# A change to a kernel

A Trainium2 kernel in raw Bass for eight cores. Each change is traced through the code before it is run; then its result is given, and at the end why.

## The inputs

From the reference program:

~~~python
D_MODEL = 1024
BATCH = 1
SEQ = 512
DEPTH = 2
Q_BLOCK = 128
SB_HEADS = 8
SB_HEAD_DIM = 64
MLA_HEADS = 8
MLA_NOPE_DIM = 64
MLA_ROPE_DIM = 32
MLA_V_DIM = 64
MLA_Q_RANK = 768
MLA_KV_RANK = 256
ROPE_THETA = 10000.0
CONV_WIDTH = D_MODEL
CONV_K = 3
D_FF = 2816
LN_EPS = 1e-5
RMS_EPS = 1e-6
DEEPNORM_ALPHA = (2 * DEPTH) ** 0.25
DEEPNORM_BETA = (8 * DEPTH) ** -0.25
N_EVEN = (DEPTH + 1) // 2
N_ODD = DEPTH // 2
SB_WIDTH = SB_HEADS * SB_HEAD_DIM
MLA_WIDTH = MLA_HEADS * MLA_V_DIM
MIX_IN_SPLITS = (SB_WIDTH, 2 * SB_WIDTH, 3 * SB_WIDTH,
                 3 * SB_WIDTH + MLA_Q_RANK, 3 * SB_WIDTH + MLA_Q_RANK + MLA_KV_RANK)
MIX_IN_WIDTH = 3 * SB_WIDTH + MLA_Q_RANK + MLA_KV_RANK + MLA_ROPE_DIM
kernel_name = "hybrid_stickbreak_mla_shortconv_macaron"
_drawn_inputs = setup_inputs
def setup_inputs(seed: int = 0) -> dict:
    key = jax.random.key(seed)
    ks = jax.random.split(key, 16)
    n = lambda k, shape: jax.random.normal(k, shape, jnp.float32)
    mix_out_in = SB_WIDTH + MLA_WIDTH
    return {
        "x": n(ks[0], (BATCH, SEQ, D_MODEL)),
        "ln_g": 1.0 + 0.02 * n(ks[1], (DEPTH, 3, D_MODEL)),
        "ln_b": 0.02 * n(ks[2], (DEPTH, 3, D_MODEL)),
        "ffn_w_gate": _dense(ks[3], (DEPTH, 2, D_MODEL, D_FF), D_MODEL),
        "ffn_w_up": _dense(ks[4], (DEPTH, 2, D_MODEL, D_FF), D_MODEL),
        "ffn_w_down": _dense(ks[5], (DEPTH, 2, D_FF, D_MODEL), D_FF, DEEPNORM_BETA),
        "mix_w_in": _dense(ks[6], (N_EVEN, D_MODEL, MIX_IN_WIDTH), D_MODEL),
        "mla_q_norm_g": 1.0 + 0.02 * n(ks[7], (N_EVEN, MLA_Q_RANK)),
        "mla_w_uq": _dense(ks[8], (N_EVEN, MLA_Q_RANK, MLA_HEADS * (MLA_NOPE_DIM + MLA_ROPE_DIM)), MLA_Q_RANK),
        "mla_kv_norm_g": 1.0 + 0.02 * n(ks[9], (N_EVEN, MLA_KV_RANK)),
        "mla_w_ukv": _dense(ks[10], (N_EVEN, MLA_KV_RANK, MLA_HEADS * (MLA_NOPE_DIM + MLA_V_DIM)), MLA_KV_RANK),
        "mix_w_out": _dense(ks[11], (N_EVEN, mix_out_in, D_MODEL), mix_out_in, DEEPNORM_BETA),
        "conv_w_in": _dense(ks[12], (N_ODD, D_MODEL, 3 * CONV_WIDTH), D_MODEL),
        "conv_w": _dense(ks[13], (N_ODD, CONV_K, CONV_WIDTH), CONV_K),
        "conv_w_out": _dense(ks[14], (N_ODD, CONV_WIDTH, D_MODEL), CONV_WIDTH, DEEPNORM_BETA),
    }
def setup_inputs(seed=0):
    import zlib
    import numpy as np
    out = dict(_drawn_inputs(seed))
    spreads = {}
    factors = {'mla_q_norm_g': 8.0, 'mla_kv_norm_g': 8.0}
    for name, (base, spread) in spreads.items():
        noise = np.random.default_rng([zlib.crc32(name.encode()), seed]).standard_normal(out[name].shape)
        drawn = base * np.exp(spread * noise) if base else spread * noise
        out[name] = __import__('jax').numpy.asarray(drawn.astype(out[name].dtype))
    for name, factor in factors.items():
        out[name] = (out[name] * factor).astype(out[name].dtype)
    return out
~~~

## The kernel

This version passes the check below. Parts that the changes do not touch are left out, as marked.

~~~python
from contextlib import ExitStack
import numpy as np
import concourse.bass as bass
from concourse import mybir
F32 = mybir.dt.float32
F32R = mybir.dt.float32r
ALU = mybir.AluOpType
ACT = mybir.ActivationFunctionType
AX = mybir.AxisListType
CORES = 8
P = 128
S = 512
# ... lines 13 to 15 left out
TT = S // P
# ... lines 17 to 40 left out
GROUP = HEADS // 2
GW = GROUP * R
# ... lines 43 to 96 left out
C_MIXER = C_HALO_FIRST + R + -(P + R) % 8
C_TRI, C_ONES, C_OWN_ROWS, C_REST_COLS, C_TRI_OWN = (C_MIXER + P * n for n in range(5))
# ... lines 99 to 102 left out
C_COLS = C_ROPE + TT * ROPE
# ... lines 104 to 130 left out
POOL_LO = [U_CQ + 3, U_QSB + 1]
def build_trunk(nc, x, stream, ln_g, ln_b, q_norm_g, kv_norm_g, taps_in, consts, out):
    with ExitStack() as ctx:
        at = [16512]
        def place(name, shape, dt, offset=None):
            size = int(np.prod(shape[1:])) * 4
            if offset is None:
                offset = at[0]
                at[0] += size + -size % 32
            return nc.alloc_sbuf_tensor_at(name, shape, dt, offset=offset)
        def sem(name):
            return ctx.enter_context(nc.semaphore(name))
        w_at = at[0]
        w_hi = [place(f"w_hi{s}", [P, UNIT], F32R) for s in range(SLOTS)]
        w_lo = [place(f"w_lo{s}", [P, UNIT], F32R) for s in range(SLOTS)]
        raw_at = at[0]
        raw = [place(f"raw{s}", [P, UNIT], F32) for s in range(SLOTS)]
        a_lo = [place(f"a_lo{s}", [P, 4, K4, P], F32R, raw_at + 4 * UNIT * s) for s in range(SLOTS)]
        left7_hi = [place(f"left7_hi{a}", [P, 7, K4, P], F32R, w_at + 7 * 2048 * a) for a in range(2)]
        sums_at = w_at + 2 * 7 * 2048
        sums = [place(f"sums{a}", [P, 4, K4, P], F32, sums_at + 4 * UNIT * a) for a in range(2)]
        sums_lo = [place(f"sums_lo{a}", [P, 4, K4, P], F32R, sums_at + 4 * UNIT * a) for a in range(2)]
        cst_at = at[0]
        cst = place("cst", [P, C_COLS], F32)
        qg = place("qg", [P, Q_RANK], F32)
        kvg = place("kvg", [P, KV_RANK], F32)
        taps = place("taps", [P, 3, KT], F32)
        gb_at = at[0]
        gb = place("gb", [P, 2, D], F32)
        stats = place("stats", [P, 2, 6], F32)
        mean_var = place("mean_var", [P, 2], F32)
        veps = place("veps", [P, 1], F32)
        rstd = place("rstd", [P, 1], F32)
        half_neg = place("half_neg", [P, 1], F32)
        sq_sum = place("sq_sum", [P, 1 + TT], F32)
        mean_sq = place("mean_sq", [P, 1 + TT], F32)
        rms = place("rms", [P, 1 + TT], F32)
        neg_max = place("neg_max", [P, HEADS], F32)
        p_sum = place("p_sum", [P, HEADS], F32)
        z0 = at[0]
        xT_hi = place("xT_hi", [P, KT, S], F32R)
        xT_lo = place("xT_lo", [P, KT, S], F32R)
        xn = place("xn", [P, TT, D], F32)
        h = place("h", [P, FT, S], F32)
        left_at = at[0]
        h_up = place("h_up", [P, 2, S], F32, left_at)
        more_left_at = left_at + 8448
        tail_at = more_left_at + 4 * UNIT
        KB = 1024
        left_hi = [place(f"left_hi{n}", [P, 2, S], F32R, left_at + at_n) for n, at_n in enumerate((14 * KB, 0))]
        left_lo = [place(f"left_lo{n}", [P, 2, S], F32R, left_at + at_n) for n, at_n in enumerate((18 * KB, 4 * KB))]
        block_at_x = {"B11": z0, "B21": z0 + 8 * KB, "T1": z0 + 16 * KB, "T2": z0 + 24 * KB, "B22": z0 + 32 * KB,
                      "T3": z0 + 40 * KB, "B12": z0 + 84 * KB, "T4": left_at + 4 * KB}
        xb_hi = {b: place(f"{b}_hi", [P, K4, TOK], F32R, o) for b, o in block_at_x.items()}
        xb_lo = {b: place(f"{b}_lo", [P, K4, TOK], F32R, o + 4 * KB) for b, o in block_at_x.items()}
        xb_full = {b: place(f"{b}_full", [P, K4, TOK], F32, block_at_x[b] + 4 * KB) for b in ("T1", "T2", "T3", "T4")}
        xb_full.update({b: place(f"{b}_full", [P, K4, TOK], F32, o) for b, o in (("B11", z0 + 76 * KB),
                                                                              ("B21", z0 + 80 * KB))})
        down0_hi = place("down0_hi", [P, UNIT], F32R, z0)
        down0_lo = place("down0_lo", [P, UNIT], F32R, z0 + 8 * KB)
        spare_at = z0 + 36 * KB
        cq_nat = place("cq_nat", [P, Q_RANK], F32, spare_at)
        qsb_nat = place("qsb_nat", [P, SB_W], F32, spare_at + 3 * KB)
        q_nat = place("q_nat", [P, HEADS, MQ], F32, spare_at + 5 * KB)
        rot = [place(f"rot{n}", [P, HEADS * ROT], F32, spare_at + 8 * KB + 512 * n) for n in range(4)]
        qT_sb = place("qT_sb", [P, GROUP, PW], F32, spare_at + 10 * KB)
        block_at = z0 + 52 * KB
        kT_sb = place("kT_sb", [P, GROUP, S], F32, block_at)
        v_sb = place("v_sb", [P, TT, SB_W], F32, block_at + 8 * KB)
        kT_mla = place("kT_mla", [P, HEADS, S], F32, block_at + 16 * KB)
        v_mla = place("v_mla", [P, TT, SB_W], F32, block_at + 32 * KB)
        qT_mla = place("qT_mla", [P, HEADS, R], F32, spare_at + 12 * KB + 64)
        ckv_nat = place("ckv_nat", [P, TT, CKV], F32, tail_at)
        ckvT_hi = place("ckvT_hi", [P, KVK, S], F32R, gb_at)
        ckvT_lo = place("ckvT_lo", [P, KVK, S], F32R, gb_at + 4 * KB)
        sticks = [place("stick0", [P, TT, GW], F32, tail_at), place("stick1", [P, TT, GW], F32, z0)]
        sbw = [place(f"sbw{g}", [P, TT, GW], F32, z0 + 4224 * (1 + g)) for g in range(2)]
        prob = [place(f"prob{n}", [P, S], F32, at_n) for n, at_n in
# ... lines 209 to 214 stand in the diff
        mixT_lo = place("mixT_lo", [P, KT, R], F32R, left_at + 2112)
        hT_hi = [place(f"hT_hi{n}", [P, 2, R], F32R, left_at + 4224 + 544 * n) for n in range(2)]
        hT_lo = [place(f"hT_lo{n}", [P, 2, R], F32R, left_at + 5312 + 544 * n) for n in range(2)]
        cqT_hi = place("cqT_hi", [P, QK, R], F32R, left_at + 10624)
        cqT_lo = place("cqT_lo", [P, QK, R], F32R, left_at + 12224)
        h_nat = [place(f"h_nat{n}", [P, CHUNK], F32, tail_at + KB * n) for n in range(2)]
        g_nat = place("g_nat", [P, CHUNK], F32, tail_at + 2 * KB)
        u_nat = place("u_nat", [P, SB_W], F32, tail_at)
        c_nat = place("c_nat", [P, SB_W], F32, tail_at + 2 * KB)
        conv_tap = place("conv_tap", [P, GROUP, OWN], F32, tail_at + 2 * KB)
        b_nat = place("b_nat", [P, SB_W], F32, tail_at + 4 * KB)
        conv_acc = place("conv_acc", [P, GROUP, OWN], F32, tail_at + 6 * KB)
        xo_own = place("xo_own", [P, KT, OWN], F32, left_at)
        mix_own = place("mix_own", [P, KT, OWN], F32, left_at + 4224)
        hT_own = [place(f"hT_own{n}", [P, 2, OWN], F32, left_at + 4224 + 512 * n) for n in range(2)]
        y_high = place("y_high", [P, HALF], F32, tail_at)
        raw += [place(f"raw_block{n}", [P, UNIT], F32, block_at + 8 * KB * n) for n in range(BLOCKS)]
        raw += [place(f"raw_more{n}", [P, UNIT], F32, more_at[n]) for n in range(MORE)]
        raw += [place(f"raw_freed{n}", [P, UNIT], F32, w_at + 8 * KB * (n % 2 * SLOTS + n // 2)) for n in range(2 * SLOTS)]
        ps = ctx.enter_context(nc.psum_tensor("ps", [P, 8, 512], F32))
        ps_flat = ps[:].rearrange("p b n -> p (b n)")
        ident = cst[:, C_IDENT:C_IDENT + P]
        keep = cst[:, C_KEEP:C_KEEP + TT * R].rearrange("p (t q) -> p t q", t=TT)
        penalty = cst[:, C_PEN:C_PEN + TT * R].rearrange("p (t q) -> p t q", t=TT)
        causal = cst[0:R, C_CAUSAL:C_CAUSAL + S]
        rope = cst[:, C_ROPE:C_ROPE + TT * ROPE].rearrange("p (t n) -> p t n", t=TT)
        halo_first = cst[0:R, C_HALO_FIRST:C_HALO_FIRST + R]
        x_in = [sem(f"x_in{t}") for t in range(TT)]
        ident_in = sem("ident_in")
        consts_in = sem("consts_in")
        gains_in = sem("gains_in")
        first_in = [sem(f"first_in{n}") for n in range(2)]
        raw_full = [sem(f"raw_full{s}") for s in range(RAW_SLOTS)]
        gb_full = sem("gb_full")
        out_stored = sem("out_stored")
        w_hi_done = sem("w_hi_done")
        w_lo_done = sem("w_lo_done")
        pool_lo_done = sem("pool_lo_done")
        unit_done = sem("unit_done")
        y_done = sem("y_done")
        a_hi_done = sem("a_hi_done")
        a_lo_done = sem("a_lo_done")
        sums_ready = sem("sums_ready")
        product_done = sem("product_done")
        part_kept = sem("part_kept")
        corner_done = sem("corner_done")
        xb_hi_done = sem("xb_hi_done")
        xb_copied = sem("xb_copied")
        xb_ready = sem("xb_ready")
        t_made = sem("t_made")
        turned = sem("turned")
        xT_hi_done = sem("xT_hi_done")
        xT_ready = sem("xT_ready")
        var_ready = sem("var_ready")
        rstd_ready = sem("rstd_ready")
        x_done = sem("x_done")
        pool_ready = sem("pool_ready")
        dve_step = sem("dve_step")
        act_step = sem("act_step")
        silu_done = sem("silu_done")
        h_done = sem("h_done")
        left_hi_done = sem("left_hi_done")
        left_ready = sem("left_ready")
        cq_squared = sem("cq_squared")
        ckv_squared = sem("ckv_squared")
        mean_ready = sem("mean_ready")
        rms_ready = sem("rms_ready")
        cq_ready = sem("cq_ready")
        cq_turned = sem("cq_turned")
        cqT_hi_done = sem("cqT_hi_done")
        cqT_ready = sem("cqT_ready")
        qsb_copied = sem("qsb_copied")
        qsb_turned = sem("qsb_turned")
        q_cleared = sem("q_cleared")
        qsb_ready = sem("qsb_ready")
        ckv_ready = sem("ckv_ready")
        ckv_turned = sem("ckv_turned")
        ckvT_hi_done = sem("ckvT_hi_done")
        ckvT_ready = sem("ckvT_ready")
        kr_placed = sem("kr_placed")
        qn_copied = sem("qn_copied")
        qr_ready = sem("qr_ready")
        q_turned = sem("q_turned")
        qT_ready = sem("qT_ready")
        ksb_done = sem("ksb_done")
        ksb_act = sem("ksb_act")
        ksb_dve = sem("ksb_dve")
        vsb_done = sem("vsb_done")
        vsb_act = sem("vsb_act")
        vsb_dve = sem("vsb_dve")
        kn_done = sem("kn_done")
        kn_act = sem("kn_act")
        kn_dve = sem("kn_dve")
        mv_done = sem("mv_done")
        mv_act = sem("mv_act")
        mv_dve = sem("mv_dve")
# ... lines 311 to 316 stand in the diff
        sb_pv_done = sem("sb_pv_done")
        s_done = sem("s_done")
        max_ready = sem("max_ready")
        exp_done = sem("exp_done")
        p_ready = sem("p_ready")
        p_turned = sem("p_turned")
        pT_copied = sem("pT_copied")
        mla_pv_done = sem("mla_pv_done")
        mix_hi_done = sem("mix_hi_done")
        mix_ready = sem("mix_ready")
        g_done = sem("g_done")
        ho_done = sem("ho_done")
        ho_turned = sem("ho_turned")
        hT_hi_done = sem("hT_hi_done")
        hT_ready = sem("hT_ready")
        c_copied = sem("c_copied")
        b_copied = sem("b_copied")
        u_done = sem("u_done")
        ub_turned = sem("ub_turned")
        y_high_copied = sem("y_high_copied")
        def done(u):
            if u in STAGE_LAST:
                n = STAGE_LAST.index(u)
                return y_done, 2 * TT + 2 * n
            return unit_done, u + 1 - sum(last < u for last in STAGE_LAST)
        def lo_done(u):
            if u in POOL_LO:
                return pool_lo_done, POOL_LO.index(u) + 1
            return w_lo_done, u + 1 - sum(v < u for v in POOL_LO)
        def split_places(u):
            return (down0_hi, down0_lo) if u == U_DOWN else (w_hi[u % SLOTS], w_lo[u % SLOTS])
        def blocks4(u):
            return raw[RAW_SLOT[u]][:].rearrange("p (b k n) -> p b k n", b=4, k=K4)
        def tile_of(u, f):
            return h[:, u + f, :] if u % 2 == 0 else h_up[:, f, :]
        def words(u, parts):
            if u == U_DOWN:
                return [w[:].rearrange("p (k n) -> p k n", k=parts) for w in (down0_hi, down0_lo)]
            return [w[u % SLOTS][:, 0:WIDTH[u]].rearrange("p (k n) -> p k n", k=parts) for w in (w_hi, w_lo)]
        OWN_FFNS = (U_FFN2, U_FFN3, U_FFN4)
        Y_BANKS = {1: (2, 3), 2: (4, 5), 3: (4, 5), 4: (4, 5), 5: (4, 5)}
        TURN_BANK = 6
        SPARE_BANK = 0
        UKV_BANKS = (2, 3)
        KSB_BANKS, VSB_BANKS = (3, 7, 4, 5), (4, 5)
        MLA_S_BANKS, MLA_T_BANKS, MLA_PV_BANKS = (0, 1), (6, 7), (2, 3)
        SB_PV_BANKS = (0, 1)
        CONV_TURN_BANKS = ((3, 6), (7, 0))
        ROWS = {1: R, 2: R, 3: R, 4: OWN, 5: OWN}
        block = ctx.enter_context(nc.Block())
        @block.sync
        def _(sp):
            room = {U_OUT: done(U_UQ + 2), U_OUT + 1: (q_turned, 1), U_OUT + 3: (s_done, GROUP),
                    U_FFN2 + 3: (s_done, HEADS), U_FFN2 + 4: (mla_pv_done, GROUP), U_FFN2 + 5: done(U_VSB + 1),
                    U_FFN2 + 6: done(U_VSB + 1), U_FFN2 + 9: (z_done, 2), U_FFN2 + 10: (z_done, 2),
                    U_FFN2 + 12: (logw_ready, 2), U_FFN2 + 13: (sb_pv_done, 2), U_FFN2 + 14: (sb_pv_done, 2),
                    U_FFN2 + 15: (sb_pv_done, 2)}
            def load_unit(u):
                s = RAW_SLOT[u]
                before = [v for v in range(u) if RAW_SLOT[v] == s]
                if before:
                    sp.wait_ge(*(lo_done(before[-1]) if U_DOWN <= before[-1] < U_COUT else done(before[-1])))
                elif s >= FREED0:
                    sp.wait_ge(*done(split_last((s - FREED0) // 2)))
                elif U_BLOCKS <= u < U_BLOCKS + BLOCKS:
                    sp.wait_ge(left_ready, 2 * (u - U_BLOCKS) + 3)
                if u in room:
                    sp.wait_ge(*room[u])
                sp.dma_start(raw[s][:, 0:WIDTH[u]], stream[u, :, 0:WIDTH[u]]).then_inc(raw_full[s], 16)
            def load_x(t):
                sp.dma_start(xn[:, t, :], x[t * P:(t + 1) * P, :]).then_inc(x_in[t], 16)
            sp.dma_start(ident, consts[:, C_IDENT:C_IDENT + P]).then_inc(ident_in, 16)
            for half, (cut, part) in enumerate(zip(FIRST_CUTS, first_in)):
                for t in (2 * half, 2 * half + 1):
                    load_x(t)
                sp.dma_start(raw[0][:, cut], stream[0, :, cut]).then_inc(part, 16)
            load_unit(1)
            load_unit(2)
            sp.dma_start(cst[:, P:C_COLS], consts[:, P:C_COLS]).then_inc(consts_in, 16)
# ... lines 396 to 408 left out
        def _(pe):
# ... lines 410 to 419 left out
            def wait_raw(u, parts):
                pe.wait_ge(raw_full[RAW_SLOT[u]], 16 * RAW_FILL[u])
                return raw[RAW_SLOT[u]][:].rearrange("p (k n) -> p k n", k=parts)
# ... lines 423 to 515 left out
            for u in range(U_DOWN, U_CQ - 2):
# ... lines 517 to 521 left out
                for n, (t, half) in enumerate(order):
# ... lines 523 to 662 left out
                if n == 1:
                    pe.wait_ge(ksb_dve, 1)
                for i in range(TT):
                    mm = pe.transpose(ps[:, MLA_T_BANKS[n % 2], i * R:(i + 1) * R],
                                      prob[n % 4][0:R, i * P:(i + 1) * P], ident[0:R, 0:R])
                mm.then_inc(p_turned, 1)
            def mla_mix(m):
                pe.wait_ge(pT_copied, PAIR * (m + 1))
                if m == 0:
                    pe.wait_ge(mv_act, 2)
                    pe.wait_ge(mv_dve, 2)
                for i in range(TT):
                    mm = pe.matmul(ps[:, MLA_PV_BANKS[m // PAIR], m % PAIR * PW:(m % PAIR + 1) * PW], v_mla[:, i, m * P:(m + 1) * P],
                                   pT[m % 2][:, i, :, :], start=i == 0, stop=i == TT - 1)
                mm.then_inc(mla_pv_done, 1)
            wait_unit(U_KSB)
            keys(0, 0)
            pe.wait_ge(ckv_ready, TT + 1)
            for t in range(TT):
                cut = slice(t * P, (t + 1) * P)
                for k in range(KVK):
                    pe.transpose(ps[:, 4 + k, cut], ckv_nat[:, t, k * P:(k + 1) * P], ident)
                mm = pe.transpose(ps[0:MQ, 6, cut], ckv_nat[:, t, CKV - MQ:CKV], ident)
            mm.then_inc(ckv_turned, 1)
            wait_unit(U_KSB + 1)
            keys(0, 1)
            keys(1, 0)
            keys(1, 1)
            pe.wait_ge(qn_copied, 1)
            pe.wait_ge(qr_ready, 1)
            for n in range(HEADS):
                mm = pe.transpose(ps[0:MQ, n // GROUP, (n % GROUP) * R:(n % GROUP + 1) * R], q_nat[0:R, n, :],
                                  ident[0:R, 0:R])
            mm.then_inc(q_turned, 1)
            pe.wait_ge(qsb_ready, 2)
            pe.wait_ge(ksb_act, 1)
            pe.wait_ge(ckvT_ready, 1)
            wait_unit(U_UKV)
            for m in range(GROUP):
                latent_keys(m)
            keys(2, 0)
            mla_scores(0)
            mla_scores(1)
            keys(2, 1)
            mla_scores(2)
            keys(3, 0)
            mla_scores(3)
            mla_turn(0)
            keys(3, 1)
            mla_turn(1)
            mla_scores(4)
            latent_values(0)
            latent_values(1)
            mla_turn(2)
            mla_scores(5)
            latent_values(2)
            latent_values(3)
            mla_turn(3)
            mla_scores(6)
            wait_unit(U_VSB)
            values(0, 0)
            mla_mix(0)
            mla_turn(4)
            mla_scores(7)
            wait_unit(U_VSB + 1)
            values(0, 1)
            mla_mix(1)
            mla_turn(5)
            values(1, 0)
            mla_turn(6)
            values(1, 1)
            mla_mix(2)
            mla_turn(7)
            def scores(g):
                for i in range(TT):
                    for j in range(PAIR):
                        m = PAIR * g + j
                        mm = pe.matmul(ps[:, 4 * g + i, j * PW:(j + 1) * PW], kT_sb[:, m, i * P:(i + 1) * P],
# ... lines 741 to 754 stand in the diff
                pe.wait_ge(sbw_ready, g + 1)
                for j in range(PAIR):
                    m, cut = PAIR * g + j, slice(j * PW, (j + 1) * PW)
                    for i in range(TT):
                        mm = pe.matmul(ps[:, SB_PV_BANKS[g], cut], v_sb[:, i, m * P:(m + 1) * P], sbw[g][:, i, cut],
                                       start=i == 0, stop=i == TT - 1)
                mm.then_inc(sb_pv_done, 1)
            def out_unit(n):
                u = U_OUT + n
                wait_unit(u)
                hi, lo = words(u, 2)
                for half in range(2):
                    cut = slice(half * HALF, (half + 1) * HALF)
                    for k in range(2):
                        kt = (GROUP + 2 * n + k) % KT
                        mm = own_product(Y_BANKS[1][half], HALF, (mixT_hi[:, kt, :], mixT_lo[:, kt, :]),
                                         (hi[:, k, cut], lo[:, k, cut]), n == k == 0, n == 3 and k == 1)
                    if n == 3:
                        mm.then_inc(y_done, 1)
                if n < 3:
                    mm.then_inc(unit_done, 1)
            pe.wait_ge(max_ready, HEADS)
            pe.wait_ge(ksb_act, 2)
            pe.wait_ge(ksb_dve, 2)
            values(2, 0)
            mla_mix(3)
            values(2, 1)
            pe.wait_ge(mix_ready, 4)
            scores(0)
            values(3, 0)
            values(3, 1)
            cumulate(0)
            pe.wait_ge(vsb_act, 2)
            pe.wait_ge(vsb_dve, 2)
            scores(1)
            pe.wait_ge(logw_ready, 1)
            out_unit(0)
            out_unit(1)
            cumulate(1)
            sb_mix(0)
            sb_mix(1)
            pe.wait_ge(mix_ready, 6)
            out_unit(2)
            pe.wait_ge(mix_ready, 8)
            out_unit(3)
            def xo_left(kt):
                return xo_hi[:, kt, :], xo_lo[:, kt, :]
            def own_ready(k, half):
                pe.wait_ge(xT_ready, 2 * TT + 2 * (k - 2) + half + 1)
            def keep_clock(n):
                for _ in range(n):
                    pe.matmul(ps[:, SPARE_BANK, 0:P], ident, ident, start=True, stop=True)
            def own_ffn(k, base, nth):
                a, b, d = ffn_units(base)
                rows_n = ROWS[k]
                def h_left(i, f):
                    return hT_hi[i % 2][:, f, :], hT_lo[i % 2][:, f, :]
                def gate_up(u, i, k0):
                    wait_unit(u)
                    hi, lo = words(u, 4)
                    for q in range(4):
                        kt = k0 + q
                        mm = own_product(i % 2, 2 * CHUNK, xo_left(kt), (hi[:, q, :], lo[:, q, :]), kt == 0,
                                         kt == KT - 1)
                    mm.then_inc(unit_done, 1)
                def turn_hidden(i):
                    pe.wait_ge(ho_done, CHUNKS * nth + i + 1)
                    for f in range(2):
                        mm = pe.transpose(ps[:, 2 + i % 2, f * rows_n:(f + 1) * rows_n],
                                          h_nat[i % 2][0:rows_n, f * P:(f + 1) * P], ident[0:rows_n, 0:rows_n])
                    mm.then_inc(ho_turned, 1)
                def down(i):
                    u, last = d[i], i == CHUNKS - 1
                    wait_unit(u)
                    pe.wait_ge(hT_ready, CHUNKS * nth + i + 1)
                    hi, lo = words(u, 2)
                    for half in range(2):
                        cut = slice(half * HALF, (half + 1) * HALF)
# ... lines 833 to 919 left out
            for j in range(2):
                for n, read in enumerate((c_copied, u_done, b_copied)):
# ... lines 922 to 938 left out
        def _(act):
            steps = [0]
            def step(inst):
                inst.then_inc(act_step, 1)
                steps[0] += 1
# ... lines 944 to 1008 left out
            for n, block in enumerate(("T1", "T3", "T2", "T4")):
# ... lines 1010 to 1118 left out
            def mla_mix_high(b):
                act.wait_ge(mla_pv_done, PAIR * (b + 1))
                for a in range(2):
                    rows_a = slice(HD * a, HD * a + HD)
                    src = ps[rows_a, MLA_PV_BANKS[b], 0:GW].rearrange("p (j a q) -> p j a q", j=PAIR, a=2)
                    mix_high(rows_a, slice(GROUP + PAIR * b, GROUP + PAIR * (b + 1)), src[:, :, a, :])
            def sb_mix_high(g):
                act.wait_ge(sb_pv_done, g + 1)
                for a in range(2):
                    rows_a = slice(HD * a, HD * a + HD)
                    src = ps[rows_a, SB_PV_BANKS[g], 0:GW].rearrange("p (j a q) -> p j a q", j=PAIR, a=2)
                    mix_high(rows_a, slice(PAIR * g, PAIR * (g + 1)), src[:, :, a, :])
            act.preload_act_table_set("natural_log_exp_and_others")
            def softplus(g):
                z = ps[:, 4 * g:4 * g + 4, 0:GW]
                act.wait_ge(z_done, g + 1)
                step(act.activation(sticks[g][:], z, ACT.Abs))
                act.wait_ge(act_step, steps[0])
                step(act.activation(sticks[g][:], sticks[g][:], ACT.Exp, scale=-1.0))
                act.wait_ge(act_step, steps[0])
                act.activation(sticks[g][:], sticks[g][:], ACT.Ln, bias=1.0).then_inc(log_ready, 1)
            def weights(g):
                act.wait_ge(logw_ready, g + 1)
                act.activation(sbw[g][:], sbw[g][:], ACT.Exp).then_inc(sbw_ready, 1)
# ... lines 1143 to 1233 left out
        def _(dve):
            steps = [0]
            def step(inst):
                inst.then_inc(dve_step, 1)
                steps[0] += 1
            def settle():
                dve.wait_ge(dve_step, steps[0])
# ... lines 1241 to 1266 left out
            def norm_stats(n, rows_n, t, banks, scale, stage):
                rows_ = slice(0, rows_n)
                y0 = 2 * t if stage == 0 else 2 * TT + 2 * (stage - 1)
                for half, cut in enumerate(halves()):
                    y = ps[rows_, banks[half], :]
                    if stage >= 4 and half == 1:
                        dve.wait_ge(y_high_copied, stage - 3)
                        y = y_high[rows_, :]
                    else:
                        dve.wait_ge(y_done, y0 + half + 1)
                    step(dve.scalar_tensor_tensor(xn[rows_, t, cut], xn[rows_, t, cut], ALPHA / scale, y,
                                                  ALU.mult, ALU.add))
                    settle()
                    step(dve.bn_stats(stats[rows_, half, :], xn[rows_, t, cut]))
                settle()
                step(dve.bn_aggr(mean_var[rows_, :], stats[rows_, :, :].rearrange("p a b -> p (a b)")))
                settle()
                dve.tensor_scalar(veps[rows_, :], mean_var[rows_, 1:2], LN_EPS / scale ** 2, None,
                                  ALU.add).then_inc(var_ready, 1)
            def norm_apply(n, rows_n, t, stage):
                rows_ = slice(0, rows_n)
                dve.wait_ge(gb_full, 32 * (stage + 1))
                for cut in halves() if stage else [slice(0, D)]:
                    step(dve.scalar_tensor_tensor(xn[rows_, t, cut], xn[rows_, t, cut], mean_var[rows_, 0:1],
                                                  gb[rows_, 0, cut], ALU.subtract, ALU.mult))
                    settle()
                    dve.wait_ge(rstd_ready, n + 1)
                    dve.scalar_tensor_tensor(xn[rows_, t, cut], xn[rows_, t, cut], rstd[rows_, :], gb[rows_, 1, cut],
                                             ALU.mult, ALU.add).then_inc(x_done, 1)
# ... lines 1296 to 1331 left out
            for t, cut in enumerate(halves_t):
                inst = dve.tensor_tensor(xb_full["T1"][:, :, cut], turned_block(2 + t, 0), xb_full["B11"][:, :, cut],
                                         ALU.subtract)
            inst.then_inc(t_made, 1)
            for t, cut in enumerate(halves_t):
                inst = dve.tensor_tensor(xb_full["T3"][:, :, cut], turned_block(2 + t, 1), xb_full["T3"][:, :, cut],
# ... lines 1338 to 1340 left out
            for t, cut in enumerate(halves_t):
                inst = dve.tensor_tensor(xb_full["T2"][:, :, cut], turned_block(2 + t, 1), xb_full["T1"][:, :, cut],
# ... lines 1343 to 1350 left out
            for n, block in enumerate(("T1", "T3", "T2", "T4")):
# ... lines 1352 to 1356 left out
            def make_sums(u):
# ... lines 1358 to 1361 left out
                step(dve.tensor_tensor(s[:, S1, :, :], a[:, A21, :, :], a[:, A22, :, :], ALU.add))
                dve.tensor_tensor(s[:, S3, :, :], a[:, A11, :, :], a[:, A21, :, :], ALU.subtract)
                settle()
                step(dve.tensor_tensor(s[:, S2, :, :], s[:, S1, :, :], a[:, A11, :, :], ALU.subtract))
                settle()
# ... lines 1367 to 1379 left out
            def corner11(u):
# ... lines 1381 to 1383 left out
                dve.tensor_tensor(c, c, product(u, 1), ALU.add).then_inc(corner_done, 1)
            def corner22(u):
                dve.wait_ge(part_kept, kept_parts(u, K_U4))
                dve.tensor_tensor(corner(u, 1, 1), corner(u, 0, 1), product(u, 2), ALU.add).then_inc(corner_done, 1)
            def corner12(u):
                dve.wait_ge(product_done, products(u, D_P3))
                c = corner(u, 0, 1)
                dve.tensor_tensor(c, c, product(u, 3), ALU.add).then_inc(corner_done, 1)
            def corner21(u):
                dve.wait_ge(*done(u))
                c = corner(u, 1, 0)
                dve.tensor_tensor(c, c, product(u, 2), ALU.add).then_inc(corner_done, 1)
# ... lines 1396 to 1456 left out
            def root_mean(col, n_cols, width, scale):
                rows_ = slice(0, R if col == 0 else P)
                dve.tensor_scalar(mean_sq[rows_, col:col + n_cols], sq_sum[rows_, col:col + n_cols],
                                  1.0 / (width * scale ** 2), RMS_EPS / scale ** 2, ALU.mult,
                                  ALU.add).then_inc(mean_ready, 1)
            dve.wait_ge(cq_squared, 1)
            root_mean(0, 1, Q_RANK, MLA_SCALE)
            dve.wait_ge(gains_in, 32)
            dve.wait_ge(rms_ready, 1)
            dve.scalar_tensor_tensor(cq_nat[0:R, :], ps_flat[0:R, 0:Q_RANK], rms[0:R, 0:1], qg[0:R, :], ALU.mult,
                                     ALU.mult).then_inc(cq_ready, 1)
            turn_lo(3)
            split_lo(U_CKV + 1)
            split_lo(U_UQ)
            dve.wait_ge(cqT_hi_done, 1)
            dve.tensor_tensor(cqT_lo[:], ps[:, 3, 0:QK * R].rearrange("p (k n) -> p k n", k=QK), cqT_hi[:],
                              ALU.subtract).then_inc(cqT_ready, 1)
            dve.wait_ge(qsb_turned, 1)
            dve.wait_ge(q_cleared, 1)
            for a in range(2):
                rows_a = slice(HD * a, HD * a + HD)
                dve.tensor_copy(qT_sb[rows_a, :, a * R:(a + 1) * R],
                                ps[rows_a, 2, 0:GW].rearrange("p (m q) -> p m q", m=GROUP)).then_inc(qsb_ready, 1)
            split_lo(U_UQ + 1)
            split_lo(U_UQ + 2)
            dve.wait_ge(ckv_squared, TT)
            root_mean(1, TT, KV_RANK, 1.0)
            def rotate(x1, x2, cos, sin, out1, out2, scratch, ready):
                a, b, c, d = scratch
                dve.tensor_tensor(a, x1, cos, ALU.mult)
                step(dve.tensor_tensor(b, x2, sin, ALU.mult))
                dve.tensor_tensor(c, x2, cos, ALU.mult)
                step(dve.tensor_tensor(d, x1, sin, ALU.mult))
                dve.wait_ge(dve_step, steps[0] - 1)
                step(dve.tensor_tensor(out1, a, b, ALU.subtract))
                dve.wait_ge(dve_step, steps[0] - 1)
                dve.tensor_tensor(out2, c, d, ALU.add).then_inc(ready, 1)
            k_rot = ps[:, 4:4 + TT, KV_RANK:CKV]
            dve.wait_ge(consts_in, 32)
            rotate(k_rot[:, :, 0:ROT], k_rot[:, :, ROT:ROPE], rope[:, :, 0:ROT], rope[:, :, ROT:ROPE],
                   ckv_nat[:, :, KV_RANK:KV_RANK + ROT], ckv_nat[:, :, KV_RANK + ROT:CKV],
                   [r[:, 0:TT * ROT].rearrange("p (t n) -> p t n", t=TT) for r in rot], ckv_ready)
            split_lo(U_KSB)
            settle()
            dve.wait_ge(rms_ready, 2)
            for t in range(TT):
                dve.scalar_tensor_tensor(ckv_nat[:, t, 0:KV_RANK], ps[:, 4 + t, 0:KV_RANK], rms[:, 1 + t:2 + t],
                                         kvg[:], ALU.mult, ALU.mult).then_inc(ckv_ready, 1)
            split_lo(U_KSB + 1)
            dve.wait_ge(*done(U_KSB - 1))
            dve.wait_ge(ckv_ready, 1)
            q_rot = ps[0:R, 1, 0:HEADS * ROPE].rearrange("p (h n) -> p h n", h=HEADS)
            cos, sin = (rope[0:R, 0, n * ROT:(n + 1) * ROT].unsqueeze(1).broadcast_to([R, HEADS, ROT])
                        for n in range(2))
            rotate(q_rot[:, :, 0:ROT], q_rot[:, :, ROT:ROPE], cos, sin, q_nat[0:R, :, HD:HD + ROT],
                   q_nat[0:R, :, HD + ROT:MQ], [r[0:R, :].rearrange("p (h n) -> p h n", h=HEADS) for r in rot],
                   qr_ready)
            dve.wait_ge(ckvT_hi_done, 1)
            dve.tensor_tensor(ckvT_lo[:], ps[:, 4:4 + KVK, :], ckvT_hi[:], ALU.subtract).then_inc(ckvT_ready, 1)
            split_lo(U_UKV)
            def keys_copy(m):
                dve.wait_ge(*((ksb_done, m + 1) if m < GROUP - 1 else done(U_KSB + 1)))
                dve.tensor_copy(kT_sb[:, m, :], ps[:, KSB_BANKS[m], :]).then_inc(ksb_dve, 1)
            def latent_keys_copy(m):
                dve.wait_ge(kn_done, m + 1)
                for a in range(2):
                    dve.tensor_copy(kT_mla[0:HD, 2 * m + a, :],
                                    ps[HD * a:HD * a + HD, UKV_BANKS[m % 2], :]).then_inc(kn_dve, 1)
            def latent_values_copy(t):
                dve.wait_ge(*((mv_done, t + 1) if t < TT - 1 else done(U_UKV)))
                dve.tensor_copy(v_mla[:, t, :], ps[:, UKV_BANKS[t % 2], :]).then_inc(mv_dve, 1)
            def values_copy(t):
                dve.wait_ge(*((vsb_done, t + 1) if t < TT - 1 else done(U_VSB + 1)))
                dve.tensor_copy(v_sb[:, t, :], ps[:, VSB_BANKS[t % 2], :]).then_inc(vsb_dve, 1)
            def per_head(mask):
                return mask.unsqueeze(2).broadcast_to([P, TT, GROUP, R])
            def heads(w):
                return w.rearrange("p t (m q) -> p t m q", m=GROUP)
            def stick(g):
                z = ps[:, 4 * g:4 * g + 4, 0:GW]
                dve.wait_ge(log_ready, g + 1)
                step(dve.scalar_tensor_tensor(sticks[g][:], z, 0.0, sticks[g][:], ALU.max, ALU.add))
# ... lines 1539 to 1544 stand in the diff
                                  ALU.add).then_inc(logw_ready, 1)
            def mix_low(n, rows_g, tiles, src):
                dve.wait_ge(mix_hi_done, n + 1)
                dve.tensor_tensor(mixT_lo[rows_g, tiles, :], src, mixT_hi[rows_g, tiles, :],
                                  ALU.subtract).then_inc(mix_ready, 1)
            def mla_mix_low(b):
                for a in range(2):
                    rows_a = slice(HD * a, HD * a + HD)
                    src = ps[rows_a, MLA_PV_BANKS[b], 0:GW].rearrange("p (j a q) -> p j a q", j=PAIR, a=2)
                    mix_low(PAIR * b + a, rows_a, slice(GROUP + PAIR * b, GROUP + PAIR * (b + 1)), src[:, :, a, :])
            def sb_mix_low(g):
                for a in range(2):
                    rows_a = slice(HD * a, HD * a + HD)
                    src = ps[rows_a, SB_PV_BANKS[g], 0:GW].rearrange("p (j a q) -> p j a q", j=PAIR, a=2)
                    mix_low(GROUP + PAIR * g + a, rows_a, slice(PAIR * g, PAIR * (g + 1)), src[:, :, a, :])
            def mla_max(n):
                dve.wait_ge(s_done, n + 1)
                if n >= 4:
                    dve.wait_ge(p_turned, n - 3)
                p = prob[n % 4][0:R, :]
                step(dve.tensor_tensor(p, ps[0:R, MLA_S_BANKS[n % 2], :], causal, ALU.add))
                settle()
                dve.tensor_reduce(neg_max[0:R, n:n + 1], p, AX.X, ALU.max, negate=True).then_inc(max_ready, 1)
            def mla_norm(n):
                dve.wait_ge(exp_done, n + 1)
                step(dve.reciprocal(p_sum[0:R, n:n + 1], p_sum[0:R, n:n + 1]))
                settle()
                p = prob[n % 4][0:R, :]
                dve.tensor_scalar(p, p, p_sum[0:R, n:n + 1], None, ALU.mult).then_inc(p_ready, 1)
            keys_copy(1)
            dve.wait_ge(q_turned, 1)
            dve.tensor_copy(qT_mla[0:MQ, :, :].rearrange("p (b h) q -> p b h q", b=2),
                            ps[0:MQ, 0:2, 0:GW].rearrange("p b (h q) -> p b h q", h=GROUP)).then_inc(qT_ready, 1)
            latent_keys_copy(1)
            latent_keys_copy(3)
            mla_max(0)
            mla_max(1)
            mla_norm(0)
            mla_norm(1)
            mla_max(2)
            mla_norm(2)
            mla_max(3)
            mla_norm(3)
            keys_copy(3)
            split_lo(U_VSB)
            mla_max(4)
            latent_values_copy(1)
            split_lo(U_VSB + 1)
            mla_norm(4)
            mla_max(5)
            latent_values_copy(3)
            mla_norm(5)
            split_lo(U_OUT)
            mla_max(6)
            mla_norm(6)
            mla_max(7)
            mla_norm(7)
            mla_mix_low(0)
            values_copy(1)
            mla_mix_low(1)
            stick(0)
            values_copy(3)
            split_lo(U_OUT + 1)
            split_lo(U_OUT + 2)
            log_weights(0)
            stick(1)
            split_lo(U_OUT + 3)
            split_lo(U_FFN2)
            log_weights(1)
            sb_mix_low(0)
            sb_mix_low(1)
            close_own(1, 1.0)
            def own_ffn(k, base, nth):
                a, b, d = ffn_units(base)
                rows_n = ROWS[k]
                def hidden_lo(i):
                    dve.wait_ge(hT_hi_done, CHUNKS * nth + i + 1)
                    dve.tensor_tensor(hT_lo[i % 2][:], ps[:, 2 + i % 2, 0:2 * rows_n].rearrange("p (f q) -> p f q", f=2),
# ... lines 1623 to 1658 left out
            def conv_half(j):
                u_bank, b_bank = CONV_TURN_BANKS[j]
                u = ps[:, u_bank, 0:GW].rearrange("p (m q) -> p m q", m=GROUP)
# ... lines 1662 to 1665 left out
                def tap(n, dst):
                    w = taps[:, n, GROUP * j:GROUP * (j + 1)].unsqueeze(2).broadcast_to([P, GROUP, OWN])
                    step(dve.tensor_tensor(dst[:], u[:, :, n:n + OWN], w, ALU.mult))
                    settle()
                tap(0, conv_acc)
                for n in range(1, 3):
                    tap(n, conv_tap)
                    step(dve.tensor_tensor(conv_acc[:], conv_acc[:], conv_tap[:], ALU.add))
                    settle()
                gate = ps[:, b_bank, 0:GW].rearrange("p (m q) -> p m q", m=GROUP)[:, :, HALO:R]
# ... lines 1676 to 1697 left out
        def _(pool):
# ... lines 1699 to 1723 left out
            for n, (rows_n, cols) in enumerate(((R, slice(0, 1)), (P, slice(1, 1 + TT)))):
                pool.wait_ge(mean_ready, n + 1)
                for c in range(cols.start, cols.stop):
                    inst = pool.tensor_tensor(rms[0:rows_n, c:c + 1], mean_sq[0:rows_n, c:c + 1], half_neg[0:rows_n, :],
# ... lines 1728 to 1740 left out
    place = core * OWN + np.concatenate([np.arange(OWN), np.arange(-HALO, 0), np.arange(OWN, S - HALO)])
    return place % S
def shape_constants(core):
# ... lines 1744 to 1747 left out
    c[:, C_TRI:C_TRI + P] = row >= col
    c[:, C_ONES:C_ONES + P] = 1.0
    c[:, C_OWN_ROWS:C_OWN_ROWS + P] = row < R
    c[:, C_REST_COLS:C_REST_COLS + P] = col >= R
    order = np.arange(P) + np.where(np.arange(P) < OWN, 2 * S, np.where(np.arange(P) < R, S, 0))
    c[:, C_TRI_OWN:C_TRI_OWN + P] = order[:, None] >= order[None, :]
# ... lines 1754 to 1764 left out
def weight_stream(w):
# ... lines 1766 to 1803 left out
    for j in range(2):
        for n, part in enumerate((1, 2, 0)):
# ... lines 1806 to 1823 left out
    for core in range(CORES):
# ... lines 1825 to 1834 left out
~~~

## The check

Each version is built for the chip and then run in the instruction-level simulator with its race detector on. The run must end, and the outputs must be finite and agree with the reference within bounds. A version can fail by a data race, a semaphore race, a deadlock, NaN or inf, wrong values, a read of memory that it has not written, or a refusal by the build. The simulator fills memory that was never written with NaN and refuses most reads of bytes that still belong to an earlier tile.

## Change 1, to the kernel above

~~~diff
--- before.py
+++ after.py
@@ -209,6 +209,7 @@
                 enumerate((tail_at, tail_at + 2 * KB, tail_at + 4 * KB, spare_at + 8 * KB))]
         pT = [place(f"pT{n}", [P, TT, PAIR, R], F32, left_at + 4224 + 2112 * n) for n in range(2)]
         more_at = [z0 + 8 * KB * n for n in range(4)] + [spare_at, spare_at + 8 * KB, more_left_at, cst_at + 4 * C_MIXER]
+        later_sum = [place(f"later_sum{g}", [P, 2, GW], F32, left_at + 4224 + 2112 * g) for g in range(2)]
         xo_hi = place("xo_hi", [P, KT, R], F32R, left_at)
         xo_lo = place("xo_lo", [P, KT, R], F32R, left_at + 2112)
         mixT_hi = place("mixT_hi", [P, KT, R], F32R, left_at)
@@ -311,6 +312,7 @@
         z_done = sem("z_done")
         log_ready = sem("log_ready")
         stick_ready = sem("stick_ready")
+        later_ready = sem("later_ready")
         cum_done = sem("cum_done")
         logw_ready = sem("logw_ready")
         sbw_ready = sem("sbw_ready")
@@ -741,14 +743,15 @@
                                        qT_sb[:, m, :], start=j == 0, stop=False, skip_group_check=True)
                 mm.then_inc(z_done, 1)
             def cumulate(g):
-                pe.wait_ge(stick_ready, g + 1)
+                pe.wait_ge(later_ready, g + 1)
                 for i in range(TT):
+                    later = [sticks[g][:, TT - 1, :]] if i == TT - 2 else [later_sum[g][:, i, :]] if i < TT - 2 else []
                     if i == 0:
-                        parts = [(0, C_TRI_OWN)] + [(j, C_REST_COLS) for j in range(1, TT)]
+                        parts = [(sticks[g][:, 0, :], C_TRI_OWN)] + [(r, C_REST_COLS) for r in later]
                     else:
-                        parts = [(0, C_OWN_ROWS), (i, C_TRI)] + [(j, C_ONES) for j in range(i + 1, TT)]
-                    for n, (j, c) in enumerate(parts):
-                        mm = pe.matmul(ps[:, 4 * g + i, 0:GW], cst[:, c:c + P], sticks[g][:, j, :], start=False,
+                        parts = [(sticks[g][:, 0, :], C_OWN_ROWS), (sticks[g][:, i, :], C_TRI)] + [(r, C_ONES) for r in later]
+                    for n, (rows_, c) in enumerate(parts):
+                        mm = pe.matmul(ps[:, 4 * g + i, 0:GW], cst[:, c:c + P], rows_, start=False,
                                        stop=n == len(parts) - 1, skip_group_check=True)
                 mm.then_inc(cum_done, 1)
             def sb_mix(g):
@@ -1539,6 +1542,10 @@
                 settle()
                 dve.tensor_tensor(heads(sticks[g][:]), heads(sticks[g][:]), per_head(keep),
                                   ALU.mult).then_inc(stick_ready, 1)
+                dve.wait_ge(stick_ready, g + 1)
+                step(dve.tensor_tensor(later_sum[g][:, 1, :], sticks[g][:, 2, :], sticks[g][:, 3, :], ALU.add))
+                settle()
+                dve.tensor_tensor(later_sum[g][:, 0, :], sticks[g][:, 1, :], later_sum[g][:, 1, :], ALU.add).then_inc(later_ready, 1)
             def log_weights(g):
                 dve.wait_ge(cum_done, g + 1)
                 dve.tensor_tensor(heads(sbw[g][:]), heads(ps[:, 4 * g:4 * g + 4, 0:GW]), per_head(penalty),
~~~

### Trace

1. Hunks in order.
 - `later_sum` places two F32 tiles `[P, 2, GW]` at `left_at + 4224 + 2112 * g`.
 - `later_ready` is one new semaphore.
 - `cumulate` waits on `later_ready` instead of `stick_ready`. It uses one summed moving operand where there were several, writing banks `4 * g + i`.
 - `stick` gains a wait on `stick_ready`, two adds and an increment of `later_ready`.

2. Sizes. `GROUP` is 4 and `GW = GROUP * R`. The `pT` stride is 2112 bytes, and `[TT, PAIR, R]` of fp32 is 32·R bytes, so R = 66 and GW = 264. OWN plus a halo of 2 agrees. `later_sum[g]` takes 2·264·4 = 2112 bytes, so the tiles lie at left_at+4224..6336 and 6336..8448. No total grows, because the offset is explicit.

3. Who else uses these bytes?
 - `pT[0]` and `pT[1]` lie at exactly the same addresses.
 - `mixT_hi` and `mixT_lo` each hold 8·66·4 = 2112 bytes, so they end at left_at+4224.
 - `more_left_at` is left_at+8448, so `raw_more6` begins where `later_sum[1]` ends.
 - `v_mla` runs from z0+84 KiB to z0+92 KiB. `left_at` is z0 + 16+16+16+44 KiB = z0+92 KiB, so they only touch.
 - `cqT_hi` starts at left_at+10624.
 - `hT_hi`, `hT_lo`, `mix_own` and `hT_own` overlap but belong to later stages. `left_hi`, `left_lo`, `h_up` and T4 belong to earlier ones.

4. Could DVE overwrite `pT` while PE still reads it? The last readers are `mla_mix(2)` on `pT[0]` and `mla_mix(3)` on `pT[1]`. PE issues `mla_mix(3)`, `values(2, 1)`, the wait `mix_ready >= 4`, then `scores(0)`, whose last matmul increments `z_done` to 1. The Trainium skill's TensorE page states that matmuls complete in program order, so `z_done = 1` follows the `mla_mix(3)` reads. ACT's `softplus(0)` waits for `z_done` 1 and raises `log_ready`, and `stick(0)` waits for `log_ready` 1 before anything else. There is a second chain. The `mix_ready >= 4` wait needs the fourth `mix_low`, from `mla_mix_low(1)`, whose place on DVE is before `stick(0)`. `mla_mix_high(1)` itself waits for `mla_pv_done` 4. Both tiles of `pT` are finished before the first new write.

5. What about the writers of `pT`? `mla_mix(3)` waits for `pT_copied >= PAIR * 4 = 8`, covering eight heads. Those copies are therefore complete before the matmuls that step 4 orders ahead of the new writes. The copying lines are left out, but the printed wait carries their count.

6. The DVE chain in `stick(0)`. The product with `keep` writes `sticks[0]` and raises `stick_ready` to 1. Does the next add read it stale? The skill's VectorE page warns that the pipeline drain does not protect a same-engine read after write. Here `dve.wait_ge(stick_ready, g + 1)` stands between them. The add then writes `later_sum[0][:, 1, :]` = s2+s3 and increments `dve_step`. `settle()` waits for that count. The second add reads that row with s1, writes row 0 = s1+s2+s3, and raises `later_ready` to 1. For g = 1 the waits are 2 and 2. Every dependent pair has its own wait.

7. Semaphore uniqueness: `later_ready` has one incrementing line, on DVE, raised once per g, and PE waits for 1 and then 2. `stick_ready` keeps its single printed increment per g and gains a DVE wait at its current full value. No other increment can meet either wait.

8. Does PE lose anything by no longer waiting for `stick_ready`? `later_ready = g + 1` is raised by an instruction issued after DVE passed `stick_ready >= g + 1` and the settle for row 1. Thus all of `sticks[g]` and both rows of `later_sum[g]` are complete when PE passes.

9. The arithmetic in `cumulate`, trip by trip.
 - i = 0: `later` is `later_sum[g][:, 0, :]`. Previously s1, s2, s3 were each multiplied by `C_REST_COLS`; now their sum is, and the product is linear.
 - i = 1: `later` is row 1 = s2+s3 with `C_ONES`, matching j = 2, 3.
 - i = 2: `later` is `sticks[g][:, 3, :]`, matching j = 3.
 - i = 3: `later` is empty, leaving OWN_ROWS and TRI, as `range(4, 4)` did.
 Only fp32 summation order changes. The parts number 2, 3, 3, 2, and `stop` falls on the last of each; `start=False` still accumulates onto the scores.

10. Operand legality. A moving operand `[P, 264]` of contiguous F32 against a `[P, 128]` F32 constant has the form of the former `sticks[g][:, j, :]`. The output is 264 columns in one bank. DVE's inputs are SBUF tensors starting at partition 0, so the quadrant hang condition does not arise. Neither new add touches PSUM, so no bank collision is added.

11. Can it deadlock? PE's `cumulate(0)` needs `later_ready` 1 after `values(3, 1)`. DVE reaches `stick(0)` after `values_copy(1)` and `mla_mix_low(1)`, both fed by PE work before that point. The second banks of `values(3, ·)` have their copies awaited later, by `vsb_dve` 2, after `cumulate(0)`; DVE issues `values_copy(3)` immediately after `stick(0)`. For g = 1, `log_weights(0)` needs `cum_done` 1 and precedes `stick(1)`, while PE's `cumulate(1)` follows `scores(1)`. No cycle is added.

12. Later overwriting. `sticks[0]` at `tail_at` is also read by the new adds, but those complete before `later_ready`, hence before `cum_done`, on which every later chain rests. The first `hT_hi` write in the next FFN follows `ho_turned`, produced by PE transposes after `cumulate(1)` in PE order, and so after both `later_sum` tiles were read. Loads into slots beginning at left_at+8448 do not reach the tiles.

13. Forecast: the riskiest access is the first write of `later_sum` over `pT`, closed by `z_done` following `mla_mix(3)` and by `log_ready` at the head of `stick`. The sums reproduce every former term, and both same-engine dependences carry waits. The small remaining doubt rests on left-out lines; a pass is expected.

Verdict before the run: it passes the check (chance of passing: 93 in 100).

### Result

The version passed the check.

## Why change 1 passed

A near version failed with a data race:

~~~text
RaceCondition: Single-core race (core 0)
WRITE(sbw0_133) without proper synchronization with prior op READ(xT_hi_82) which is PE instruction #2986, but this WRITE is only synchronized with PE instructions through #2978.
Prior Instruction I-3758 :  PE Matmult out=[dt.float32@ps_set+2560:[[4096, 128], [1, 512]]] in=[dt.float32r@w_lo2_54_set+1024:[[2048, 128], [1, 512]], dt.float32r@xT_hi_82_set+1408:[[4096, 128], [1, 128]]] start_tensor_calc=False stop_tensor_calc=False tile_size=(128, 128) tile_position=(0, 0) 
[cut]
~~~

From that version to this one:

~~~diff
--- before.py
+++ after.py
@@ -210,4 +210,5 @@
         pT = [place(f"pT{n}", [P, TT, PAIR, R], F32, left_at + 4224 + 2112 * n) for n in range(2)]
         more_at = [z0 + 8 * KB * n for n in range(4)] + [spare_at, spare_at + 8 * KB, more_left_at, cst_at + 4 * C_MIXER]
+        later_sum = [place(f"later_sum{g}", [P, 2, GW], F32, left_at + 4224 + 2112 * g) for g in range(2)]
         xo_hi = place("xo_hi", [P, KT, R], F32R, left_at)
         xo_lo = place("xo_lo", [P, KT, R], F32R, left_at + 2112)
@@ -745,5 +746,5 @@
                 pe.wait_ge(later_ready, g + 1)
                 for i in range(TT):
-                    later = [sticks[g][:, TT - 1, :]] if i == TT - 2 else [sbw[g][:, i, :]] if i < TT - 2 else []
+                    later = [sticks[g][:, TT - 1, :]] if i == TT - 2 else [later_sum[g][:, i, :]] if i < TT - 2 else []
                     if i == 0:
                         parts = [(sticks[g][:, 0, :], C_TRI_OWN)] + [(r, C_REST_COLS) for r in later]
@@ -1543,7 +1544,7 @@
                                   ALU.mult).then_inc(stick_ready, 1)
                 dve.wait_ge(stick_ready, g + 1)
-                step(dve.tensor_tensor(sbw[g][:, 1, :], sticks[g][:, 2, :], sticks[g][:, 3, :], ALU.add))
+                step(dve.tensor_tensor(later_sum[g][:, 1, :], sticks[g][:, 2, :], sticks[g][:, 3, :], ALU.add))
                 settle()
-                dve.tensor_tensor(sbw[g][:, 0, :], sticks[g][:, 1, :], sbw[g][:, 1, :], ALU.add).then_inc(later_ready, 1)
+                dve.tensor_tensor(later_sum[g][:, 0, :], sticks[g][:, 1, :], later_sum[g][:, 1, :], ALU.add).then_inc(later_ready, 1)
             def log_weights(g):
                 dve.wait_ge(cum_done, g + 1)
~~~

The weak point is the storage for the new sums. `stick(0)` starts once `log_ready` is 1, which rests on `z_done` 1. Since matmuls finish in program order (the Trainium skill's TensorE page), only PE work up to `scores(0)` is then sure to be over. `values(3, 0)` and `values(3, 1)` are issued after it.

The line that keeps this right places `later_sum` at `left_at + 4224 + 2112 * g`, on the `pT` bytes. The last `pT` readers, `mla_mix(2)` and `mla_mix(3)`, stand before `scores(0)`.

The near version put the sums in `sbw[g]`. `sbw[0]` covers z0+4224 to z0+8448, inside `xT_hi`. The message's read `xT_hi_82_set+1408` is kt 2, tokens 384 to 511, bytes 5632 to 6144. Its output offset 2560 is bank 5, so it is a `values(3, ...)` matmul. Row 1 of `sbw[0]` spans 5280 to 6336, so the racing write is likely the first add. The writer was ordered through PE #2978, likely the last matmul of `scores(0)`, and the read is #2986.

The exponent input that `log_weights(0)` writes to `sbw[0]` is safe: it waits for `cum_done`, and `cumulate(0)` follows `values(3, 1)`. This ordering rule comes from the code and the skill page; the message confirms the gap.

The trace in hindsight. The forecast was right. Step 4 decided it: `mla_mix(3)` precedes `scores(0)` on PE, and `z_done` then `log_ready` carry that to the first write of `later_sum[0]`. Steps 6, 7 and 9 also recount correctly: separate waits for both dependent adds, one increment of `later_ready` per g, and 2, 3, 3, 2 parts. Step 5 relied on the printed wait `PAIR * (m + 1)` = 8 because the `pT` copies are left out. Step 12 rested on a left-out line for the `hT_hi` writer's wait on `ho_turned`. The pass settles both doubts for the simulator. It does not settle them for the chip, which was not run.

To carry over. When a new intermediate reuses bytes of another tile, list every reader and writer of those bytes and check that each is compute issued on the same engine before the compute instruction whose increment releases the new write, or is ordered ahead of that write by a wait or an explicit drain; work queued after that instruction is not covered by its increment.
